# A change to a kernel

A Trainium2 kernel in raw Bass. Each change is traced through the code before it is run; then its result is given, and at the end why.

## The inputs

From the reference program:

~~~python
D_MODEL = 1024
BATCH = 1
SEQ = 256
DEPTH = 2
D_MIX = D_MODEL
SB_HEAD_DIM = 64
SB_HEADS = (D_MIX // 2) // SB_HEAD_DIM
SB_WIDTH = SB_HEADS * SB_HEAD_DIM
SB_BLOCK = 128
GLA_HEADS = 4
GLA_DV = (D_MIX // 2) // GLA_HEADS
GLA_DK = GLA_DV // 2
GLA_K_WIDTH = GLA_HEADS * GLA_DK
GLA_V_WIDTH = GLA_HEADS * GLA_DV
GLA_RANK = 16
GLA_GATE_NORM = 16.0
GLA_CHUNK = 64
D_IN_PROJ = 3 * SB_WIDTH + 2 * GLA_K_WIDTH + 2 * GLA_V_WIDTH + GLA_RANK
N_GROUPS = 4
EXPERTS_PER_GROUP = 8
TOP_K_IN_GROUP = 2
D_EXPERT = 256
N_MOD = 6
EPS = 1e-6
MIX_WIDTH = D_MODEL
LRU_WIDTH = MIX_WIDTH // 2
LRU_BLOCKS = 8
LRU_BLOCK_DIM = LRU_WIDTH // LRU_BLOCKS
CONV_WIDTH = 4
LRU_C = 8.0
N_HEADS = 8
HEAD_DIM = (MIX_WIDTH - LRU_WIDTH) // N_HEADS
N_KV = 2
Q_PER_KV = N_HEADS // N_KV
NSA_WIDTH = N_HEADS * HEAD_DIM
KV_WIDTH = N_KV * HEAD_DIM
N_BRANCHES = 3
CMP_BLOCK = 32
CMP_STRIDE = 16
SEL_BLOCK = 64
SEL_TOPN = 16
WINDOW = 512
Q_BLOCK = 128
FORCE_BONUS = 1e4
NEG = -1e30
PEER_HEADS = 8
def setup_inputs(seed=0):
    out = dict(first_inputs(seed))
    for name, value in second_inputs(seed + 1).items():
        if name != "x":
            out[name + "_2"] = value
    return out
def setup_inputs(seed=0):
    import zlib
    import numpy as np
    out = dict(_drawn_inputs(seed))
    spreads = {}
    factors = {'norm_mix': 2.733,
     'b_gk': 2.932,
     'q_gain': 8.0,
     'k_gain': 4.769,
     'gla_gain': 4.872,
     'b_router_grp': 11.707,
     'b_router_exp': 3.533,
     'lru_ba_2': 28.909,
     'lru_bx_2': 8.0,
     'cmp_pos_k_2': 30.392,
     'cmpk_b1_2': 48.414,
     'cmpk_b2_2': 64.0,
     'cmp_pos_v_2': 4.316,
     'cmpv_b1_2': 6.258,
     'cmpv_b2_2': 4.376,
     'gn_lru_g_2': 14.565,
     'gn_nsa_g_2': 15.355}
    for name, (base, spread) in spreads.items():
        noise = np.random.default_rng([zlib.crc32(name.encode()), seed]).standard_normal(out[name].shape)
        drawn = base * np.exp(spread * noise) if base else spread * noise
        out[name] = __import__('jax').numpy.asarray(drawn.astype(out[name].dtype))
    for name, factor in factors.items():
        out[name] = (out[name] * factor).astype(out[name].dtype)
    return out
~~~

## The kernel

This version passes the check below. Parts that the changes do not touch are left out, as marked.

~~~python
import itertools
import math
from contextlib import ExitStack
import numpy as np
import concourse.bass as bass
from concourse import mybir
F32 = mybir.dt.float32
U32 = mybir.dt.uint32
F32R = mybir.dt.float32r
ACT = mybir.ActivationFunctionType
ALU = mybir.AluOpType
AX = mybir.AxisListType
P = 128
D = 1024
KT = D // P
T = 256
TT = T // P
DEPTH = 2
NMOD = 6
SBH, SBD = 8, 64
# ... lines 21 to 28 left out
HD, NH, NKV, REP = 64, 8, 2, 4
# ... lines 30 to 32 left out
PH, PK, TOPK = 8, 128, 16
LN_EPS = 1e-5
ALPHA = (2 * DEPTH) ** 0.25
NEG = -1e30
SLOT = 1024
RING = 4
RING_AT = 32768
# ... lines 40 to 46 stand in the diff
MOE_PAIRS = 3 * (NE - EPG)
MOE_RAW = 6
BIG_TILES = 2
TILES = BIG_TILES + NG - 1
SLOTS_N = TILES * P
W2_IN, W2_OUT, W2_Q = 20, 8, 16
P_ORDER = [0, 1, 4, 5, 8, 9, 6, 7, 2, 3]
W2_ORDER = [*(2 * j + q for j in P_ORDER for q in range(2)), *range(W2_IN, W2_IN + W2_OUT)]
OUT_BANK = (4, 5, 0, 1)
EARLY, EARLY_1, LATE = 32, 17, 4
EARLY_PARTS = (EARLY - LATE) // 4
GDEEP = 8
PEER_SLOTS = 2 * PK - EARLY
# ... lines 60 to 90 left out
def split_order():
    order = [(0, 0), (0, 1), (0, 2), (1, 0), (1, 1), (1, 2)]
# ... lines 93 to 100 left out
def load_order(order):
    order = list(order)
    for turn in SHARED:
        rest = [pair for pair in order if pair not in ((turn, 0), (turn, 1))]
        at = max(rest.index((turn - 2, 2)) + 1, order.index((turn, 1)) - 1)
        order = rest[:at] + [(turn, 0), (turn, 1)] + rest[at:]
# ... lines 107 to 125 left out
C2, C2_N = _layout([
    ("b_in", W2_IN), ("conv_w", 16), ("conv_b", LT), ("lru_ba", LT), ("lru_bx", LT), ("lam", LT), ("gn_lru", LT),
# ... lines 128 to 131 left out
X2, X2_N = _layout([("w1k", CMPW), ("w1v", CMPW), ("w2k", 2 * HD), ("w2v", HD), ("wa", LT * P), ("wx", LT * P)])
SEMS = """x_load cst_load col_load row_load slot_done ada_used ada_acc ada_ps csilu pair_evac x_ready x_part norm_sq
norm_ss norm_rs scaled chunk_ok aux1_load glr_mm glr_ev gkz_mm gkz_ev sbv_ev gv_ev qk_sq qk_ss qk_rs qkn z_mm zm_ok
ln_ok lf_ok suf_mm arg_ok w_ok pv_mm outa_ev gl_ln gl_b gl_e1 gl_e2 gl_prod kend_mm kend_ev kv_mm states sc_mm
# ... lines 136 to 144 stand in the diff
    with ctx:
        def sb(name, shape, dt=F32):
            return ctx.enter_context(nc.sbuf_tensor(name, shape, dt))
        S = {n: ctx.enter_context(nc.semaphore(n)) for n in SEMS}
        slot_ready = [ctx.enter_context(nc.semaphore(f"slot_ready{i}")) for i in range(RING)]
# ... lines 150 to 160 left out
        ring = slots(RING_AT, RING)
# ... lines 162 to 174 left out
        PS = ctx.enter_context(nc.psum_tensor("PS", [P, 8, 512], F32))
# ... lines 176 to 181 left out
        def c2(l, name, j=0, n=None):
            o, m = C2[name]
            return col2[:, l, o + j:o + (m if n is None else j + n)]
        def area(names, at=0):
            got = {}
            for name, dims in names:
                n = int(np.prod(dims))
                v = arena[:, at:at + n]
                if len(dims) == 2:
                    v = v.rearrange("p (a b) -> p a b", b=dims[1])
                if len(dims) == 3:
                    v = v.rearrange("p (a b c) -> p a b c", b=dims[1], c=dims[2])
                got[name] = v
                at += n
            assert at <= ARENA, at
            return got
        ident, ones = cc("ident"), cc("ones")
        ADA = area([("ring", (3, D)), ("acc", (NMOD, D))], RING_AT + 4 * SLOT)
        ADA_SLOT = [ADA["ring"][:, n] for n in range(3)] + [arena[:, ADA_AT + D * n:ADA_AT + D * n + D] for n in range(3)]
        M = area([
# ... lines 202 to 235 left out
        N = area([
            ("p", (W2_IN, T)), ("wtm", (KT, TMW)), ("x2", (X2_N,)), ("vtm", (TT, 4 * HD)), ("gt", (TT, 3 * NH)),
            ("gth", (TT, 3, NH)), ("xc", (LT, T)), ("r", (LT, T)), ("i", (LT, T)), ("a0", (LT, T)), ("a1", (LT, T)),
            ("u", (LT, T)), ("gg", (LT, T)), ("lam", (6, LT)), ("blk", (2, CB // 2, 2 * NC)), ("gel", (2, 2 * NC)),
            ("gvr", (P,)), ("kc", (2 * NC,)), ("vcz", (4, HD)), ("cs", (TT, NH, 32)), ("ct", (4, P)), ("st", (3, TT * NH)),
            ("s0", (NH, T)), ("pt", (6 * NH, P)),
            ("tab", (TAB_N - 384,)),
        ])
        N["mix"] = arena[:, 5120:7168].rearrange("p (a b) -> p a b", b=T)
        N["ynsa"] = N["a0"]
        N["sq"] = arena[:, RING_AT + 6 * SLOT:RING_AT + 8 * SLOT].rearrange("p (a b) -> p a b", b=T)
        s0 = N["s0"].rearrange("p a b -> p (a b)")
# ... lines 248 to 254 stand in the diff
            ("eq", (2, 4 * TOPK * TOPK)), ("ab", (TT, 2, PH * TOPK)), ("sm", (TT, PH)), ("gate", (TT, PH * TOPK)),
            ("iu", (TT, 2 * PH, TOPK)), ("ciu", (TT, PH * TOPK)), ("hlu", (2, 2, TT * TOPK)),
        ])
        for name in ("iu", "ciu", "hlu"):
            Q[name] = Q[name].bitcast(U32)
        GT = arena[:, 0:T * PK].rearrange("p (b t) -> p b t", t=T)
        early = arena[:, RING_AT + 4 * SLOT:RING_AT + 4 * SLOT + (EARLY - LATE) * T].rearrange("p (b t) -> p b t", t=T)
        hw = h[:].rearrange("p a b -> p (a b)")
        ebT, gT = hw[:, 0:2 * T].rearrange("p (a b) -> p a b", b=T), hw[:, 2 * T:3 * T]
# ... lines 264 to 267 left out
        x_lo, x_hi = x_lh[:, 0], x_lh[:, 1]
# ... lines 269 to 279 left out
        BASE, _ = slot_base()
        BASE_SPLIT = {s: BASE[s] + W2_Q + EARLY for s in plan if s[0] == "peer"}
# ... lines 282 to 288 left out
        PAIR, at = {}, 0
# ... lines 290 to 292 left out
        SIDX = {s: i for i, s in enumerate(plan)}
# ... lines 294 to 298 left out
        LN = {s: i for i, s in enumerate([s for s in plan if s[0] in ("nsa", "peer")])}
# ... lines 300 to 329 left out
        def _(sp):
# ... lines 331 to 366 left out
            def peer(l):
# ... lines 368 to 479 left out
        def _(act):
            A = nc.scalar.activation
            def root(s, rs, bank, eps):
                act.wait_ge(S["norm_ss"], SIDX[s] + 1)
                A(rs, PS[:, bank, 0:T], ACT.Ln, scale=1.0 / D, bias=eps)
                act.drain()
                A(rs, rs, ACT.Exp, scale=-0.5).then_inc(S["norm_rs"], 1)
# ... lines 487 to 507 left out
            def mix(l):
# ... lines 509 to 512 left out
                dst = [M["qk"][:, 0:2], M["qk"][:, 2:4], M["qk"][:, 4:6], M["qk"][:, 6:8], M["gqk"][:, 0:2],
# ... lines 514 to 577 left out
            def moe(l):
# ... lines 579 to 582 left out
                def weights_hi(turn, p):
                    n = MOE_AT[turn, p]
                    for q in range(2):
                        m = 2 * n + q
                        act.wait_ge(raw_sem(m), raw_count(l, m))
                        dst = dn_hi[:, turn % 2, q] if p == 2 else gu_hi[:, turn % 2, 2 * p + q]
# ... lines 589 to 609 left out
                for u in range(NU + 3):
# ... lines 611 to 621 left out
                    if 1 <= u <= NU:
# ... lines 623 to 626 left out
                        if MU[u - 1][0] in SHARED:
                            A(hht_plain[:, (u - 1) % 2], turned, ACT.Copy).then_inc(S["hht_hi"], 1)
                        else:
                            A(hht_hi[:, (u - 1) % 2], turned, ACT.Copy).then_inc(S["hht_hi"], 1)
                    if u - 3 >= 0:
                        turn, place, e, tile = MU[u - 3]
                        if (place, e) in ((0, EPG - 1), (NG - 1, EPG - 2)):
                            act.wait_ge(S["dn_mm"], u0 + u - 3 + 1)
                            r, b = (tile, 2 * tile) if place == 0 else (BIG_TILES, 4)
                            A(yb_hi[:, r], PS[:, b:b + 2, :].rearrange("p a b -> p (a b)"), ACT.Copy).then_inc(S["yb_hi"], 1)
# ... lines 637 to 646 left out
                        weights_hi(MU[u][0] + 2, 1)
                    if 0 <= u - 3 < NU and MU_LAST[MU[u - 3][0]] == u - 3 and (MU[u - 3][0] + 2, 2) in MOE_AT:
                        act.wait_ge(S["dn_mm"], u0 + u - 3 + 1)
# ... lines 650 to 662 stand in the diff
                return PS[:, b, :].rearrange("p (a b) -> p a b", b=T)
            def nsa(l):
                n0, p0, s = BASE["nsa", l], PAIR["nsa", l], SIDX["nsa", l]
# ... lines 666 to 668 left out
                A(lam[:, 0], c2(l, "lam"), ACT.Abs)
                act.drain()
                A(lam[:, 1], lam[:, 0], ACT.Exp, scale=-1.0).then_inc(S["lam_e"], 1)
                def evac(j):
                    act.wait_ge(S["slot_done"], n0 + 2 * j + 2)
# ... lines 674 to 676 left out
                    last.then_inc(S["pair_evac"], 1)
                def exps(u):
# ... lines 679 to 683 left out
                    last.then_inc(S["att_exp"], 1)
                def turned(u):
                    o, b = unit_heads(u)[2], unit_bank(u)
                    act.wait_ge(S["att_t"], NUN * l + u + 1)
                    A(N["pt"][:, o:o + NH], PS[:, b:b + 2, :].rearrange("p a (b c) -> p (a b) c", c=P), ACT.Copy).then_inc(S["att_tev"], 1)
                def heads_out(t):
                    act.wait_ge(S["nsa_mm"], TT * l + t + 1)
                    A(N["ynsa"][:, :, P * t:P * t + P], PS[:, t, :].rearrange("p (a b) -> p a b", b=P), ACT.Copy)
                    return A(N["sq"][:, 4:8, P * t:P * t + P], PS[:, t, :].rearrange("p (a b) -> p a b", b=P), ACT.Square)
                def rms(q, bank):
# ... lines 694 to 700 stand in the diff
                act.wait_ge(S["ri_mm"], l + 1)
                for q, (buf, name) in enumerate((("r", "lru_ba"), ("i", "lru_bx"))):
                    for t in range(LT):
                        last = A(N[buf][:, t], PS[:, 4 + 2 * q + t // 2, T * (t % 2):T * (t % 2) + T], ACT.Sigmoid, bias=c2(l, name, t, 1))
                last.then_inc(S["ri_ev"], 1)
                act.wait_ge(S["tm_mm"], l + 1)
                A(N["vtm"], PS[:, 2:4, 0:4 * HD], ACT.Copy)
# ... lines 708 to 714 left out
                A(N["u"], N["a1"], ACT.Sqrt).then_inc(S["sqrt_ok"], 1)
# ... lines 716 to 750 left out
                A(N["sq"][:, 0:4], N["u"], ACT.Square).then_inc(S["g_sq"], 1)
                heads_out(0)
                rms(0, 3)
                heads_out(1).then_inc(S["g_sq"], 1)
                rms(1, 2)
                layer_norm(l, 0)
            def peer(l):
                n0, p0 = BASE["peer", l], PAIR["peer", l]
                for j in range(PH + 1):
                    if j < PH:
                        act.wait_ge(S["slot_done"], n0 + 2 * j + 2)
                        A(Q["pq"][:, 2 * j:2 * j + 2], bank_pair((p0 + j) % 4), ACT.Copy).then_inc(S["pair_evac"], 1)
                    if j:
                        hd = j - 1
                        act.wait_ge(S["ps_mm"], PH * l + hd + 1)
                        A(Q["s"][:, :, 2 * hd:2 * hd + 2], PS[:, 4 + hd % 4, :].rearrange("p (t c k) -> p t c k", t=TT, c=2),
                          ACT.Copy).then_inc(S["ps_ev"], 1)
                n0 += W2_Q
                def early_gelu(e):
                    act.wait_ge(S["slot_done"], n0 + e + 1)
                    A(early[:, e], PS[:, 2 + e % 2, 0:T], ACT.Gelu_apprx_tanh).then_inc(S["gelu_ok"], 1)
                for e in range(EARLY_1 - 3):
                    early_gelu(e)
                act.wait_ge(S["pk_top"], l + 1)
                A(Q["cv"], Q["cv"], ACT.Exp).then_inc(S["pk_exp"], 1)
# ... lines 776 to 782 stand in the diff
                    A(GT[:, :, 4 * g:4 * g + 4], PS[:, 4 + g % 4, :].rearrange("p (t b) -> p b t", b=PK), ACT.Copy).then_inc(S["g_ev"], 1)
                def one_hot(i):
                    if i >= GDEEP:
                        act.wait_ge(S["pt_mm"], T * l + i - GDEEP + 1)
                    ob = OB[:, i % GDEEP]
                    A(ob, cc("iota"), ACT.Abs, scale=-1.0, bias=ebT[:, 1, i:i + 1])
                    act.drain()
                    A(ob, ob, ACT.Relu, scale=-1.0, bias=1.0).then_inc(S["pt_b"], 1)
# ... lines 791 to 802 left out
                def late_gelu(j):
                    e = EARLY - LATE + j
                    act.wait_ge(S["slot_done"], n0 + e + 1)
                    if j >= 2:
                        act.wait_ge(S["ag_ok"], (EARLY_PARTS + LATE) * l + EARLY_PARTS + j - 1)
                    A(pb[:, j % 2], PS[:, 4 + j, 0:T], ACT.Gelu_apprx_tanh).then_inc(S["gelu_ok"], 1)
                def first_hi(n):
                    act.wait_ge(S["ag_ok"], (EARLY_PARTS + LATE) * l + min(2 * n + 2, EARLY_PARTS))
# ... lines 811 to 823 left out
                def step(i, first):
                    for j in range(PEER_STEP):
                        for c in range(2):
                            split_hi(("peer", l), EARLY + 2 * j + c, i, 2)
                        act.wait_ge(S["slot_done"], n0 + 1 if first and j == 0 else n0 + 2 * (PEER_STEP * i + j))
                        act.wait_ge(S["pw_ok"], PK * l + EARLY + PEER_STEP * i + j - 1)
                        A(pb[:, j % 2], PS[:, 4 + j, 0:T], ACT.Copy).then_inc(S["up_lo"], 1)
                        act.wait_ge(S["up_sum"], (PK - EARLY) * l + PEER_STEP * i + j + 1)
                        A(pb[:, j % 2], pb[:, j % 2], ACT.Gelu_apprx_tanh).then_inc(S["gelu_ok"], 1)
# ... lines 833 to 843 stand in the diff
            fns = {"mix": mix, "moe": moe, "nsa": nsa, "peer": peer}
            for kind, l in plan:
                fns[kind](l)
        @block.vector
        def _(dve):
# ... lines 849 to 882 left out
            def mix(l):
# ... lines 884 to 904 left out
                d, src, dst = 1, b0, b1
                while d < CHUNK:
# ... lines 907 to 909 left out
                    src, dst, d = dst, src, 2 * d
# ... lines 911 to 957 left out
                for c in range(NCH - 1):
                    for hh in range(GH):
                        o, q = GDK * (hh % 2), hh // 2
                        b, c0 = 6 - 2 * (c % 2), T * (c // 2)
# ... lines 962 to 995 left out
            def moe(l):
# ... lines 997 to 1120 left out
                for u in range(NU + 3):
# ... lines 1122 to 1144 left out
                    if 0 <= u - 3 < NU:
# ... lines 1146 to 1148 left out
                        if (place, e) in ((0, EPG - 1), (NG - 1, EPG - 2)):
                            r, b = (tile, 2 * tile) if place == 0 else (BIG_TILES, 4)
                            dve.wait_ge(S["yb_hi"], (BIG_TILES + 1) * l + r + 1)
                            V.tensor_tensor(yb_lo[:, r], PS[:, b:b + 2, :].rearrange("p a b -> p (a b)"), yb_hi[:, r].bitcast(F32),
                                            ALU.subtract).then_inc(S["yb_lo"], 1)
# ... lines 1154 to 1156 left out
                        last = V.scalar_tensor_tensor(x[:, k], PS[:, j, T * (k % 2):T * (k % 2) + T],
                                                      mods[:, l, 40 + k:41 + k], x[:, k], ALU.mult, ALU.add)
                    last.then_inc(S["x_part"], 1)
# ... lines 1160 to 1172 stand in the diff
                dve.wait_ge(S["lam_e"], l + 1)
                V.tensor_scalar(lam[:, 2], lam[:, 1], 2.0, None, ALU.add)
                V.memset(N["gvr"], 0.0)
# ... lines 1176 to 1178 left out
                V.reciprocal(lam[:, 3], lam[:, 2])
# ... lines 1180 to 1193 left out
                for j in range(2):
                    dve.wait_ge(S["pair_evac"], p0 + j + 1)
# ... lines 1196 to 1247 left out
                    V.tensor_tensor(sv, sv, bc(ast[:, 2, 0:nh], nk), ALU.mult).then_inc(S["p_ok"], 1)
# ... lines 1249 to 1294 left out
                V.tensor_tensor(csv, csv, bc(st[:, 0], NC), ALU.subtract).then_inc(S["cs_max"], 1)
# ... lines 1296 to 1305 left out
                dve.wait_ge(S["pair_evac"], p0 + 10)
                V.tensor_tensor(N["u"], N["xc"], N["gg"], ALU.mult).then_inc(S["ylru_ok"], 1)
                dve.wait_ge(S["g_rs"], 2 * l + 1)
                for t in range(LT):
                    last = V.scalar_tensor_tensor(N["mix"][:, t], N["u"][:, t], c2(l, "gn_lru", t, 1), N["rs"][:, 0:T], ALU.mult, ALU.mult)
                last.then_inc(S["mix2_ok"], 1)
                dve.wait_ge(S["g_rs"], 2 * l + 2)
                for t in range(LT):
# ... lines 1314 to 1325 stand in the diff
                v, iu, wk = Q["v"], Q["iu"], Q["wk"]
                def top16(rows):
                    for val, _, src, _ in rows:
# ... lines 1329 to 1340 left out
                for hd in range(PH):
                    dve.wait_ge(S["ps_ev"], PH * l + hd + 1)
# ... lines 1343 to 1402 left out
                    V.tensor_tensor(GT[:, e], GT[:, e], early[:, e], ALU.mult).then_inc(S["ag_ok"], 1)
# ... lines 1404 to 1407 left out
                    V.tensor_tensor(lo, f, hi.bitcast(F32), ALU.subtract).then_inc(S["pw_ok"], 1)
# ... lines 1409 to 1411 left out
                    V.tensor_tensor(GT[:, e], GT[:, e], pb[:, j % 2], ALU.mult).then_inc(S["ag_ok"], 1)
# ... lines 1413 to 1415 left out
                for b in range(EARLY):
                    if b < LATE:
                        late(b)
                    if b >= 2:
                        dve.wait_ge(S["slot_done"], n0 + b - 1)
                    share(GT[:, b], b)
                    split_lo(("peer", l), b)
                    if 0 <= b - RING < KT:
# ... lines 1424 to 1426 left out
                        V.tensor_tensor(x_lo[:, k], x[:, k], x_hi[:, k].bitcast(F32), ALU.subtract).then_inc(S["xs_ok"], 1)
                n0 += EARLY
                def step(i, first):
                    for j in range(PEER_STEP):
# ... lines 1431 to 1434 left out
                        dve.wait_ge(S["up_lo"], (PK - EARLY) * l + PEER_STEP * i + j + 1)
                        V.tensor_tensor(f, f, PS[:, 4 + j, T:2 * T], ALU.add).then_inc(S["up_sum"], 1)
                        dve.wait_ge(S["gelu_ok"], PK * l + b + 1)
                        dve.wait_ge(S["slot_done"], n0 + j - 1 if first and j < 2 else n0 + 2 * (PEER_STEP * i + j) - 1)
                        g = GT[:, b] if isinstance(b, int) else GT[:, bass.ds(b, 1)].rearrange("p b t -> p (b t)")
                        V.tensor_tensor(f, f, g, ALU.mult)
                        dve.drain()
                        share(f, j)
# ... lines 1443 to 1456 stand in the diff
            for kind, l in plan:
                fns[kind](l)
# ... lines 1459 to 1468 stand in the diff
            def wait_split(s, m, i=0, per=0):
                pe.wait_ge(S["lo_done"], SPLIT[s] + m - BASE_SPLIT[s] + 1 + RING * per * i)
            def parts(m, c0, c1):
                return w_hi[:, m % RING, c0:c1], w_lo[:, m % RING, c0:c1]
            def ada_steps(l, m0, m1, bank):
                pe.wait_ge(S["ada_acc"], 3 * l + min(m1, 3))
                for j in range(KT * m0, KT * m1):
                    last = mm(PS[:, bank, j:j + 1], ADA["acc"][:, j // KT, P * (j % KT):P * (j % KT) + P], ones[:, 0:1], start=True, stop=True)
# ... lines 1477 to 1482 left out
            def squares(s, sq, j, bank=7):
                pe.wait_ge(S["norm_sq"], 4 * SIDX[s] + j + 1)
                for k in (2 * j, 2 * j + 1):
                    last = mm(PS[:, bank, 0:T], ones, sq[:, k], start=k == 0, stop=k == KT - 1)
                if j == 3:
                    last.then_inc(S["norm_ss"], 1)
            def pairs(n0, p0, n, rhs, ready=None):
                for j in range(n):
                    if p0 + j >= 4:
                        pe.wait_ge(S["pair_evac"], p0 + j - 3)
# ... lines 1493 to 1502 left out
            def mixed(l):
                n0, p0, half = BASE["mix", l] + W1_IN, PAIR["mix", l] + 8, KT // 2
# ... lines 1505 to 1536 left out
            def mix(l):
# ... lines 1538 to 1577 left out
                def heads(g):
                    w = M[f"z{g}"]
                    pe.wait_ge(S["w_ok"], 2 * l + g + 1)
                    for i in range(4):
                        hh = 4 * g + 2 * (i % 2) + i // 2
                        o, c0 = SBD * (hh % 2), T * (i % 2)
# ... lines 1584 to 1624 left out
                for c in range(NCH - 1):
                    r0, t = CHUNK * (c % 2), c // 2
                    b, c0 = 6 - 2 * (c % 2), T * (c // 2)
# ... lines 1628 to 1636 left out
                for hh in range(GH):
                    o, q = GDK * (hh % 2), hh // 2
                    for t in range(TT):
                        r = 2 * hh + t
                        b, c0 = r // 4, P * (r % 4)
                        chunks = [c for c in (2 * t, 2 * t + 1) if c]
                        rs = 4 * (hh % 2) + hh // 2 * 2 + t
# ... lines 1644 to 1661 left out
            def scatter_first(l):
                pe.wait_ge(S["yb_lo"], (BIG_TILES + 1) * l + BIG_TILES)
                for k in range(KT):
                    dst = PS[:, k // 2, T * (k % 2):T * (k % 2) + T]
# ... lines 1666 to 1672 left out
            def moe(l):
# ... lines 1674 to 1681 left out
                for k in range(KT):
                    pe.wait_ge(S["chunk_ok"], KT * SIDX[s] + k + 1)
                    for t in range(TT):
                        last = mm(PS[:, 6, 64 * t:64 * t + NG + NE], h[:, k, P * t:P * t + P], E["wr"][:, k], start=False, stop=k == KT - 1,
                                  skip_group_check=True)
# ... lines 1687 to 1705 left out
                def gather(n):
                    ks, cols = gathered_part(n)[0]
                    tiles = slice(0, BIG_TILES) if n < 2 else slice(BIG_TILES, TILES)
                    for p, part in enumerate((tok_hi, tok_lo)):
                        for t in range(TT):
# ... lines 1711 to 1713 left out
                            for i, k in enumerate(range(ks.start, ks.stop)):
                                if n < 2:
                                    dst = PS[:, k // 2, T * (k % 2):T * (k % 2) + T]
                                else:
                                    dst = PS[:, (4, 0, 2, 4)[n - 2] + i, 0:SLOTS_N - T]
                                first_ = p == 0 and t == 0 and (n >= 2 or k % 2 == 0)
                                last = mm(dst, part[:, t, P * k:P * k + P], sel[:, t, tiles], start=first_, stop=p == 1 and t == TT - 1,
                                          skip_group_check=True)
# ... lines 1722 to 1737 left out
                for u in range(NU + 2):
                    if u < NU:
                        turn, place, e, tile = MU[u]
                        b, c0 = turn % 2, P * tile
# ... lines 1742 to 1753 left out
                        dst = PS[:, 6 + u % 2, :].rearrange("p (a c) -> p a c", c=P)
# ... lines 1755 to 1780 left out
                    if u == 1:
                        pe.wait_ge(S["ga_lo"], GA_N * (l + 1))
                        for i in range(TILES):
                            for t in range(TT):
                                c0 = T * i + P * t
                                last = nc.tensor.transpose(PS[:, c0 // 512, c0 % 512:c0 % 512 + P], sel[:, t, i].bitcast(F32), ident)
                        last.then_inc(S["rt_pe"], 1)
                    if u >= 2:
# ... lines 1789 to 1800 left out
                        for f in range(FT):
                            for q in range(2):
# ... lines 1803 to 1810 left out
                                last = mm3(PS[:, b0 + q, :], (hht_hi[:, r, f], hht_lo[:, r, f]),
# ... lines 1812 to 1816 left out
                for k in range(KT):
                    for part in (yb_hi, yb_lo):
                        last = mm(PS[:, k // 2, T * (k % 2):T * (k % 2) + T], part[:, BIG_TILES, P * k:P * k + P], selT[:, TILES - 1],
# ... lines 1820 to 1835 stand in the diff
                    o, n = X2[name]
                    return N["x2"][0:rows, o:o + n]
                def gates():
# ... lines 1839 to 1884 left out
                def scores(u):
# ... lines 1886 to 1893 left out
                    for hp in range(nh):
                        hh = 2 * hp + par if t else 2 * (hp % 4) + hp // 4
                        o, j, g = HD * (hh % 2), hh // 2, hh // REP
                        c0 = hp * nk
# ... lines 1898 to 1900 left out
                def turn(u):
                    b = unit_bank(u)
                    pe.wait_ge(S["p_ok"], NUN * l + u + 1)
                    for i in range(NH):
                        last = nc.tensor.transpose(PS[:, b + i // 4, P * (i % 4):P * (i % 4) + P], N["sv"][u][:, P * i:P * i + P], ident)
                    last.then_inc(S["att_t"], 1)
                def heads(t, brs):
                    for hh in range(NH):
                        par, j, g = hh % 2, hh // 2, hh // REP
                        dst = PS[HD * par:HD * par + HD, t, P * j:P * j + P]
                        if 0 in brs:
                            mm(dst, N["vcz"][:, j], N["ct"][:, 2 * t + par], start=j == 0, stop=False, skip_group_check=True)
                        for br in brs:
                            at_ = 3 * NH * br + (NH if t else 0)
                            for kt in range(t + 1):
                                last = mm(dst, N["vtm"][:, kt, HD * (2 * br + g):HD * (2 * br + g) + HD],
                                          N["pt"][:, at_ + (4 * par + j) * (t + 1) + kt], start=False, stop=br == 1 and kt == t,
                                          skip_group_check=True)
                    if 1 in brs:
                        last.then_inc(S["nsa_mm"], 1)
                def sums(q, bank):
                    pe.wait_ge(S["g_sq"], 2 * l + q + 1)
                    for t in range(LT):
                        last = mm(PS[:, bank, 0:T], ones, N["sq"][:, 4 * q + t], start=t == 0, stop=t == LT - 1)
                    last.then_inc(S["g_ss"], 1)
# ... lines 1926 to 1934 stand in the diff
                    j, q = i // 2, i % 2
                    if q == 0 and p0 + j >= 2:
                        pe.wait_ge(S["pair_evac"], p0 + j - 1)
                    wait_slot(pe, n0 + i)
                    for k in range(KT):
                        if i == 0:
                            wait_x(pe, ("nsa", l), k)
                        last = mm(PS[:, j % 2, T * q:T * q + T], ring[:, (n0 + i) % RING, P * k:P * k + P], x[:, k],
                                  start=k == 0, stop=k == KT - 1)
                    last.then_inc(S["slot_done"], 1)
# ... lines 1945 to 1974 left out
                pe.wait_ge(S["pair_evac"], p0 + 9)
                pe.wait_ge(S["att_tev"], NUN * l + 4)
                heads(0, (0, 1))
                sums(0, 3)
# ... lines 1979 to 1984 stand in the diff
                sums(1, 2)
# ... lines 1986 to 2001 stand in the diff
                    pe.wait_ge(S["pair_evac"], p0 + hd + 1)
                    if hd >= 4:
                        pe.wait_ge(S["ps_ev"], PH * l + hd - 3)
# ... lines 2005 to 2008 left out
                    last.then_inc(S["ps_mm"], 1)
                for j in pairs(n0, p0, W2_Q // 2, x, ("peer", l)):
                    if j:
                        pe.wait_ge(S["sk_load"], 16 * (l + 1))
# ... lines 2013 to 2015 left out
                def early_up(e, k):
                    if k == 0:
                        if e >= 2:
                            pe.wait_ge(S["gelu_ok"], PK * l + e - 1)
                        wait_slot(pe, n0 + e)
                    last = mm(PS[:, 2 + e % 2, 0:T], ring[:, (n0 + e) % RING, P * k:P * k + P], x[:, k], start=k == 0, stop=k == KT - 1)
                    if k == KT - 1:
                        last.then_inc(S["slot_done"], 1)
# ... lines 2024 to 2036 left out
                pe.wait_ge(S["ps_ev"], PH * (l + 1))
                for i in range(T):
                    if i % 4 == 0 and i >= 16:
                        pe.wait_ge(S["g_ev"], T // 4 * l + i // 4 - 3)
                    pe.wait_ge(S["pt_a"], T * l + i + 1)
                    if i % 4 == 3:
                        pe.wait_ge(S["pt_b"], T // 4 * l + i // 4 + 1)
                    mm(PS[:, 4 + i // 4 % 4, P * (i % 4):P * (i % 4) + P], OA[:, i % GDEEP], OB[:, i % GDEEP], start=True, stop=True)\
                        .then_inc(S["pt_mm"], 1)
                    if gate_product(i):
                        early_up(*gate_product(i))
                for j in range(LATE):
                    e = EARLY - LATE + j
                    pe.wait_ge(S["g_ev"], T // 4 * (l + 1) - LATE + j + 1)
                    wait_slot(pe, n0 + e)
                    for k in range(KT):
                        last = mm(PS[:, 4 + j, 0:T], ring[:, (n0 + e) % RING, P * k:P * k + P], x[:, k], start=k == 0, stop=k == KT - 1)
                    last.then_inc(S["slot_done"], 1)
                n0 = BASE_SPLIT["peer", l]
                def up(n, j, b, i=0, per=0):
                    pe.wait_ge(S["gelu_ok"], PK * l + b - 3)
                    wait_split(("peer", l), n, i, per)
                    for k in range(KT):
                        mm(PS[:, 4 + j % 4, :], parts(n, P * k, P * k + P)[0], x_lh[:, :, k], start=k == 0, stop=False)
# ... lines 2061 to 2076 stand in the diff
                    up(n, j, EARLY + j)
                    n += 1
                    if j:
                        down(n, j - 1, EARLY + j - 1)
                        n += 1
                with pe.Fori(1, (PK - EARLY) // PEER_STEP) as i:
                    for j in range(PEER_STEP):
                        m, b = n + 2 * j - 8, PEER_STEP * i + (EARLY + j)
# ... lines 2085 to 2104 stand in the diff
                fns[kind](l)
def _cst():
    c, tab = np.zeros((P, CST_N), np.float32), np.zeros((P, TAB_N), np.float32)
    def put(name, v):
# ... lines 2109 to 2111 left out
    put("ident", (i == j).astype(np.float32))
# ... lines 2113 to 2116 left out
    before = np.where(i < j, 0.0, NEG)
# ... lines 2118 to 2221 left out
~~~

## The check

Each version is built for the chip and then run in the instruction-level simulator with its race detector on. The run must end, and the outputs must be finite and agree with the reference within bounds. A version can fail by a data race, a semaphore race, a deadlock, NaN or inf, wrong values, a read of memory that it has not written, or a refusal by the build. The simulator fills memory that was never written with NaN and refuses most reads of bytes that still belong to an earlier tile. The race detector takes semaphore waits and drains, with what follows from them, as order. Queue order serves between TensorE's matmuls and transposes, except in the row-tile case below; on another engine it does not order a compute instruction's write after an earlier compute instruction's read, whatever the distance. It also counts as data races, when nothing orders them, two engines on one PSUM bank and 32-partition quadrant, reads included; two matmuls from different row tiles of one tiling mode into one bank and quadrant; and two Pool instructions in which different Q7 cores both read or both write the same 16 partitions, the cores being counted from each operand's start partition. A wait on an engine's compute instruction covers its earlier compute instructions. Most reads of SBUF or PSUM bytes last written under another tensor's name are refused, padding included.

## Change 1, to the kernel above

~~~diff
--- before.py
+++ after.py
@@ -40,7 +40,7 @@
 ARENA = RING_AT + 13824
 TMW = 2 * NKV * HD + NH * 3
 W1_IN, W1_OUT = 24, 8
-LN_BANK = (6, 0)
+LN_TURN = ((6, 7, 4, 5), (4, 5, 6, 7))
 W1_ORDER = [*range(16), *range(20, 24), *range(16, 20), *range(24, 32)]
 ADA_FIRST, ADA_REST = 2 * KT, (NMOD - 2) * KT
 ADA_RING, ADA_AT, ADA_HEAD = 6, 29440, 10
@@ -136,9 +136,9 @@
 sc_ok o_mm o_sq o_ss o_rs grs mixb_ok rt_load rt_pe rt_dve rt_exp tok_hi tok_lo ga_hi ga_lo
 st_ev mo_hi mo_lo up_mm silu_ok hh_ok tr_mm hht_hi hht_lo dn_mm ys_ev yb_hi yb_lo pair_gu pair_dn tm_load x2_load pads_zero tm_mm tm_ev xc_ok ri_mm ri_ev lam_e loga th_ok u_in sqrt_ok
 ylru_ok blk_ok cmp_mm cmp_ev cc_mm cs_max cs_exp cs_ok ct_ev att_mm att_max
-att_exp gvr_ok att_t att_tev nsa_mm g_sq g_ss g_rs mix2_ok ln_mu ln_c sk_load
-ps_mm ps_ev pk_ci pk_ab pk_exp pk_top pk_t pk_tev pt_a pt_b pt_mm g_ev y2t z2_ok pk_ok p_ok ag_ok gelu_ok up_lo up_sum pw_ok tab_load hi_done
-lo_done xs_ok y2_ev out_st""".split()
+att_exp gvr_ok att_t att_tev nsa_mm g_sq g_ss g_rs mix2_ok ln_z ln_var ln_rs ln_n ln_t sk_load
+ps_mm ps_ev pk_ci pk_ab pk_exp pk_top pk_t pk_tev pt_a pt_b pt_mm g_ev pk_ok p_ok ag_ok gelu_ok up_lo up_sum pw_ok tab_load hi_done
+lo_done xs_ok out_st""".split()
 def program(nc, a, out, plan=None, dumps=None):
     plan = plan or [("mix", 0), ("moe", 0), ("mix", 1), ("moe", 1), ("nsa", 0), ("peer", 0), ("nsa", 1), ("peer", 1)]
     ctx = ExitStack()
@@ -248,7 +248,11 @@
         N["sv"] = [s0[:, 0:SLOT], s0[:, SLOT:], *(arena[:, RING_AT + n * SLOT:RING_AT + (n + 1) * SLOT] for n in (4, 5, 9, 10))]
         N["ast"] = arena[:, RING_AT + 8 * SLOT:RING_AT + 8 * SLOT + 18 * NH].rearrange("p (u a b) -> p u a b", u=6, b=NH)
         N["rs"] = N["blk"].rearrange("p a m c -> p (a m c)")[:, 0:2 * T]
-        L_ = area([("sq", (KT, T)), ("rs", (T,)), ("y", (TT, D))], 16384)
+        L_ = area([("y", (TT, D))], 16384)
+        ln_st = sb("ln_st", [P, TT, 12])
+        ln_mv = sb("ln_mv", [P, TT, 4])
+        def ln_bank(q, t, half):
+            return 2 * t + half if q else OUT_BANK[2 * half + t]
         Q = area([
             ("sk", (2, PK)), ("pq", (2 * PH, T)), ("s", (TT, 2 * PH, PK)), ("wk", (4, PK)), ("v", (TT, 2 * PH, TOPK)),
             ("si", (TT, 2 * PH, TOPK)), ("cand", (4, TOPK * TOPK)), ("wk2", (4, TOPK * TOPK)), ("cv", (TT, PH * TOPK)),
@@ -650,13 +654,12 @@
                         weights_hi(MU[u - 3][0] + 2, 2)
             def layer_norm(l, q):
                 s = ("peer" if q else "nsa", l)
-                for j in range(4):
-                    act.wait_ge(S["ln_c"], 4 * LN[s] + j + 1)
-                    A(L_["sq"][:, 2 * j:2 * j + 2], x[:, 2 * j:2 * j + 2], ACT.Square).then_inc(S["norm_sq"], 1)
-                root(s, L_["rs"], LN_BANK[q] + 1, LN_EPS)
+                A(ln_mv[:, 0, 2:3], ones[:, 0:1], ACT.Sqrt)
+                act.wait_ge(S["ln_var"], LN[s] + 1)
+                A(ln_mv[:, :, 1], ln_mv[:, :, 1], ACT.Sqrt, bias=LN_EPS / ALPHA ** 2).then_inc(S["ln_rs"], 1)
                 for k in range(KT):
-                    act.wait_ge(S["scaled"], KT * SIDX[s] + k + 1)
-                    A(x[:, k], x[:, k], ACT.Identity, scale=c2(l, f"ln{q + 1}_g", k, 1), bias=c2(l, f"ln{q + 1}_b", k, 1))\
+                    act.wait_ge(S["ln_t"], KT // 2 * LN[s] + k // 2 + 1)
+                    A(x[:, k], PS[:, LN_TURN[q][k // 2], T * (k % 2):T * (k % 2) + T], ACT.Identity, scale=c2(l, f"ln{q + 1}_g", k, 1), bias=c2(l, f"ln{q + 1}_b", k, 1))\
                         .then_inc(S["chunk_ok"], 1)
                 act.drain().then_inc(S["x_ready"], 1)
             def bank_pair(b):
@@ -694,7 +697,7 @@
                     act.wait_ge(S["g_ss"], 2 * l + q + 1)
                     A(N["rs"][:, T * q:T * q + T], PS[:, bank, 0:T], ACT.Ln, scale=1.0 / 512, bias=LN_EPS)
                     act.drain()
-                    A(N["rs"][:, T * q:T * q + T], N["rs"][:, T * q:T * q + T], ACT.Exp, scale=-0.5).then_inc(S["g_rs"], 1)
+                    A(N["rs"][:, T * q:T * q + T], N["rs"][:, T * q:T * q + T], ACT.Exp, scale=-0.5, bias=-math.log(ALPHA)).then_inc(S["g_rs"], 1)
                 evac(0)
                 evac(1)
                 evac(2)
@@ -776,7 +779,7 @@
                 for e in range(EARLY_1 - 3, EARLY_1 - 1):
                     early_gelu(e)
                 act.wait_ge(S["pk_t"], l + 1)
-                A(gT, PS[:, 1, 0:T], ACT.Copy)
+                A(gT, PS[:, 1, 0:T], ACT.Copy, scale=1.0 / ALPHA)
                 A(ebT, PS[:, 0, :].rearrange("p (b c) -> p b c", c=T), ACT.Copy).then_inc(S["pk_tev"], 1)
                 def g_evac(g):
                     act.wait_ge(S["pt_mm"], T * l + 4 * g + 4)
@@ -833,11 +836,6 @@
                 step(0, True)
                 with act.Fori(1, (PK - EARLY) // PEER_STEP) as i:
                     step(i, False)
-                act.wait_ge(S["slot_done"], BASE_SPLIT["peer", l] + PEER_SLOTS)
-                for q in range(2):
-                    for t in range(TT):
-                        last = A(L_["y"][:, t, 512 * q:512 * q + 512], PS[:, 2 * t + q, :], ACT.Copy)
-                    last.then_inc(S["y2_ev"], 1)
                 layer_norm(l, 1)
             act.wait_ge(S["col_load"], 48)
             A(csil[:], ccol[:], ACT.Silu).then_inc(S["csilu"], 1)
@@ -1160,13 +1158,30 @@
                 dve.drain().then_inc(S["x_ready"], 1)
             def layer_norm(l, q):
                 s = ("peer" if q else "nsa", l)
-                dve.wait_ge(S["ln_mu"], LN[s] + 1)
-                for j in range(4):
-                    V.scalar_tensor_tensor(x[:, 2 * j:2 * j + 2], PS[:, LN_BANK[q], 0:T].unsqueeze(1).to_broadcast([P, 2, T]), -1.0 / D,
-                                           x[:, 2 * j:2 * j + 2], ALU.mult, ALU.add).then_inc(S["ln_c"], 1)
-                dve.wait_ge(S["norm_rs"], SIDX[s] + 1)
-                for k in range(KT):
-                    V.tensor_tensor(x[:, k], x[:, k], L_["rs"], ALU.mult).then_inc(S["scaled"], 1)
+                order = ((0, 0), (0, 1), (1, 0), (1, 1)) if q else ((0, 0), (1, 0), (0, 1), (1, 1))
+                for i, (t, half) in enumerate(order):
+                    if q and i < 3:
+                        dve.wait_ge(S["ln_z"], 5 * l + 2 + i + 1)
+                    elif q:
+                        dve.wait_ge(S["slot_done"], BASE_SPLIT[s] + PEER_SLOTS)
+                    elif t == 0:
+                        dve.wait_ge(S["ln_z"], 5 * l + half + 1)
+                    else:
+                        dve.wait_ge(S["slot_done"], BASE[s] + W2_IN + 4 * half + 4)
+                    V.bn_stats(ln_st[:, t, 6 * half:6 * half + 6], PS[:, ln_bank(q, t, half), :])
+                    if half:
+                        dve.drain()
+                        last = V.bn_aggr(ln_mv[:, t, 0:2], ln_st[:, t])
+                last.then_inc(S["ln_var"], 1)
+                dve.wait_ge(S["ln_rs"], LN[s] + 1)
+                V.reciprocal(ln_mv[:, :, 3], ln_mv[:, :, 1])
+                dve.drain()
+                for half in range(2):
+                    for t in range(TT):
+                        V.tensor_scalar(L_["y"][:, t, 512 * half:512 * half + 512], PS[:, ln_bank(q, t, half), :],
+                                        ln_mv[:, t, 0:1], ln_mv[:, t, 3:4], ALU.subtract, ALU.mult).then_inc(S["ln_n"], 1)
+                if not q:
+                    dve.drain().then_inc(S["pair_evac"], 4)
             def nsa(l):
                 n0, p0 = BASE["nsa", l], PAIR["nsa", l]
                 p, xc, lam = N["p"], N["xc"], N["lam"]
@@ -1314,12 +1329,6 @@
                     last = V.scalar_tensor_tensor(N["mix"][:, 4 + t], N["ynsa"][:, t], c2(l, "gn_nsa", t, 1), N["rs"][:, T:2 * T],
                                                   ALU.mult, ALU.mult)
                 last.then_inc(S["mix2_ok"], 1)
-                for j in range(4):
-                    dve.wait_ge(S["slot_done"], n0 + W2_IN + 2 * j + 2)
-                    V.scalar_tensor_tensor(x[:, 2 * j:2 * j + 2], x[:, 2 * j:2 * j + 2], ALPHA,
-                                           PS[:, OUT_BANK[j], :].rearrange("p (a b) -> p a b", b=T), ALU.mult, ALU.add)\
-                        .then_inc(S["pair_evac"], 1)
-                dve.drain()
                 layer_norm(l, 0)
             def peer(l):
                 n0 = BASE_SPLIT["peer", l]
@@ -1443,14 +1452,6 @@
                 step(0, True)
                 with dve.Fori(1, (PK - EARLY) // PEER_STEP) as i:
                     step(i, False)
-                dve.wait_ge(S["slot_done"], BASE_SPLIT["peer", l] + PEER_SLOTS - 1)
-                V.tensor_tensor(x[:], x_hi.bitcast(F32), x_lo.bitcast(F32), ALU.add)
-                dve.drain()
-                for j in range(4):
-                    dve.wait_ge(S["y2t"], 4 * l + j + 1)
-                    V.scalar_tensor_tensor(x[:, 2 * j:2 * j + 2], x[:, 2 * j:2 * j + 2], ALPHA,
-                                           PS[:, 4 + j, :].rearrange("p (b c) -> p b c", c=T), ALU.mult, ALU.add).then_inc(S["z2_ok"], 1)
-                dve.drain()
                 layer_norm(l, 1)
             fns = {"mix": mix, "moe": moe, "nsa": nsa, "peer": peer}
             dve.wait_ge(S["cst_load"], 16)
@@ -1459,10 +1460,10 @@
         @block.tensor
         def _(pe):
             mm = nc.tensor.matmul
-            def mm3(dst, w, m, start, stop):
-                mm(dst, w[0], m[0], start=start, stop=False)
-                mm(dst, w[0], m[1], start=False, stop=False)
-                return mm(dst, w[1], m[0], start=False, stop=stop)
+            def mm3(dst, w, m, start, stop, skip=False):
+                mm(dst, w[0], m[0], start=start, stop=False, skip_group_check=skip)
+                mm(dst, w[0], m[1], start=False, stop=False, skip_group_check=skip)
+                return mm(dst, w[1], m[0], start=False, stop=stop, skip_group_check=skip)
             def filler(n, bank):
                 for _ in range(n):
                     mm(PS[:, bank, 0:P], ident, ones, start=True, stop=True)
@@ -1820,16 +1821,22 @@
                                   start=False, stop=True, skip_group_check=True)
                     if k % 2:
                         last.then_inc(S["rt_pe"], 1)
-            def means(l, q, j):
+            def residual(q, half):
+                for t in range(TT):
+                    for k in range(4 * half, 4 * half + 4):
+                        mm(PS[:, ln_bank(q, t, half), P * (k % 4):P * (k % 4) + P], x[:, k, P * t:P * t + P], ident,
+                           start=k % 4 == 0, stop=False, is_transpose=True, skip_group_check=True)
+            def normed(l, q):
                 s = ("peer" if q else "nsa", l)
-                if q:
-                    pe.wait_ge(S["z2_ok"], 4 * l + j + 1)
-                else:
-                    pe.wait_ge(S["pair_evac"], PAIR[s] + 10 + j + 1)
-                for k in (2 * j, 2 * j + 1):
-                    last = mm(PS[:, LN_BANK[q], 0:T], ones, x[:, k], start=k == 0, stop=k == KT - 1)
-                if j == 3:
-                    last.then_inc(S["ln_mu"], 1)
+                filler(9, 7)
+                for k in range(KT):
+                    if k % 4 == 0:
+                        pe.wait_ge(S["ln_n"], 4 * LN[s] + 2 * (k // 4) + 2)
+                    for t in range(TT):
+                        c0 = T * (k % 2) + P * t
+                        last = nc.tensor.transpose(PS[:, LN_TURN[q][k // 2], c0:c0 + P], L_["y"][:, t, P * k:P * k + P], ident)
+                    if k % 2:
+                        last.then_inc(S["ln_t"], 1)
             def nsa(l):
                 n0, p0, s = BASE["nsa", l], PAIR["nsa", l], SIDX["nsa", l]
                 def w(name, rows=P):
@@ -1926,9 +1933,14 @@
                 def out_half(i, c):
                     n = n0 + W2_IN + i
                     wait_slot(pe, n)
-                    for k in range(4 * c, 4 * c + 4):
-                        last = mm(PS[:, OUT_BANK[i // 2], T * (i % 2):T * (i % 2) + T], ring[:, n % RING, P * k:P * k + P], N["mix"][:, k],
-                                  start=k == 0 and i % 2 == 0, stop=k == KT - 1, skip_group_check=True)
+                    c0 = P * (i % 4)
+                    for t in range(TT):
+                        for k in range(4 * c, 4 * c + 4):
+                            last = mm(PS[:, ln_bank(0, t, i // 4), c0:c0 + P], N["mix"][:, k, P * t:P * t + P],
+                                      ring[:, n % RING, P * k:P * k + P], start=False, stop=k == KT - 1 and i % 4 == 3,
+                                      skip_group_check=True)
+                        if c and t == 0 and i % 4 == 3:
+                            last.then_inc(S["ln_z"], 1)
                     if c:
                         last.then_inc(S["slot_done"], 1)
                 for i in range(W2_IN):
@@ -1979,6 +1991,7 @@
                 pe.wait_ge(S["pair_evac"], p0 + 10)
                 pe.wait_ge(S["att_tev"], NUN * l + 6)
                 heads(1, (0, 1))
+                residual(0, 0)
                 pe.wait_ge(S["mix2_ok"], 2 * l + 1)
                 out_half(0, 0)
                 out_half(1, 0)
@@ -1986,16 +1999,12 @@
                 out_half(2, 0)
                 out_half(3, 0)
                 pe.wait_ge(S["mix2_ok"], 2 * l + 2)
+                residual(0, 1)
                 for i in range(W2_OUT):
                     if i >= RING:
                         out_half(i, 0)
                     out_half(i, 1)
-                    if i % 2 and i > 1:
-                        means(l, 0, i // 2 - 1)
-                means(l, 0, 3)
-                for j in range(4):
-                    squares(("nsa", l), L_["sq"], j, LN_BANK[0] + 1)
-                filler(9, 2)
+                normed(l, 0)
             def peer(l):
                 n0, p0, s = BASE["peer", l], PAIR["peer", l], SIDX["peer", l]
                 def scores(hd):
@@ -2061,16 +2070,21 @@
                     for k in range(KT):
                         last = mm(PS[:, 4 + j % 4, T:2 * T], parts(n, P * k, P * k + P)[1], x_hi[:, k], start=False, stop=k == KT - 1)
                     last.then_inc(S["slot_done"], 1)
-                def down(n, j, b, i=0, per=0, start=False, stop=False):
+                def down(n, j, b, i=0, per=0, stop=False):
                     pe.wait_ge(S["pw_ok"], PK * l + b + 1)
                     wait_split(("peer", l), n, i, per)
                     for t in range(TT):
                         for q in range(2):
                             last = mm3(PS[:, 2 * t + q, :], (pw_hi[:, j % 2, P * t:P * t + P], pw_lo[:, j % 2, P * t:P * t + P]),
-                                       parts(n, 512 * q, 512 * q + 512), start, stop)
+                                       parts(n, 512 * q, 512 * q + 512), False, stop, skip=True)
+                            if stop and t + q < 2:
+                                last.then_inc(S["ln_z"], 1)
                     last.then_inc(S["slot_done"], 1)
+                pe.wait_ge(S["gelu_ok"], PK * l + EARLY - LATE)
+                residual(1, 0)
+                residual(1, 1)
                 for b in range(EARLY):
-                    down(n0 + b, b, b, start=b == 0)
+                    down(n0 + b, b, b)
                 n = n0 + EARLY
                 pe.wait_ge(S["xs_ok"], KT * (l + 1))
                 for j in range(PEER_STEP):
@@ -2085,20 +2099,7 @@
                         up(m, j, b, i, 2)
                         down(m + 1, j + PEER_STEP - 1, b - 1, i, 2)
                 down(n0 + PEER_SLOTS - 1, PEER_STEP - 1, PK - 1, stop=True)
-                for k in range(KT):
-                    if k % 4 == 0:
-                        pe.wait_ge(S["y2_ev"], 2 * l + k // 4 + 1)
-                    for t in range(TT):
-                        last = nc.tensor.transpose(PS[:, 4 + k // 2, T * (k % 2) + P * t:T * (k % 2) + P * t + P],
-                                                   L_["y"][:, t, P * k:P * k + P], ident)
-                    if k % 2:
-                        last.then_inc(S["y2t"], 1)
-                for j in range(4):
-                    means(l, 1, j)
-                for j in range(4):
-                    squares(("peer", l), L_["sq"], j, LN_BANK[1] + 1)
-                if l + 1 < DEPTH:
-                    filler(9, 2)
+                normed(l, 1)
             pe.wait_ge(S["cst_load"], 16)
             fns = {"mix": mix, "moe": moe, "nsa": nsa, "peer": peer}
             for kind, l in plan:
~~~

### Trace

1. Hunks in order.
- `LN_BANK` becomes `LN_TURN`, banks 6,7,4,5 (nsa) and 4,5,6,7 (peer).
- `SEMS` drops `ln_mu ln_c y2t z2_ok y2_ev`; adds `ln_z ln_var ln_rs ln_n ln_t`.
- `L_` keeps only `y` at arena words 16384..18432; new `ln_st` (24 words), `ln_mv` (8 words), `ln_bank`.
- ACT `layer_norm`: a dummy Sqrt, one Sqrt on the variances, then x from the transposed banks.
- ACT `rms` gains bias -ln(ALPHA); `gT` gains scale 1/ALPHA; the `y2_ev` copies go.
- DVE `layer_norm`: statistics from PSUM, reciprocal, `y`, and a drain adding 4 to `pair_evac`. The residual additions go.
- PE: `mm3` skip flag; `residual`, `normed` replace `means`; `out_half` is token-major; `down` loses its start; the tail of `peer` goes.

2. Scaling. The old value was z = ALPHA·x + f. The new PSUM value is v = x + f/ALPHA, so z = ALPHA·v. Normalising v needs eps/ALPHA², and the Sqrt has `bias=LN_EPS / ALPHA ** 2`. In nsa both halves of `mix` carry `N["rs"]`, and both `rms(0, 3)` and `rms(1, 2)` pass through the changed Exp: exp(-0.5·ln(..) - ln ALPHA) = rs/ALPHA. In peer the gates `gT` are scaled once and enter GT linearly. Are gates inside the Gelu? No: `GT[:, e]` multiplies `early[:, e]` after Gelu. The algebra holds.

3. Layout of `out_half`. Old: stationary weight, moving mix, giving features by tokens. New: stationary `N["mix"][:, k, P*t:..]`, moving the 128 weight columns, giving tokens by features. i=0 goes to banks 4 (t=0) and 5 (t=1), column 0; i=3 to column 384; i=4 to banks 0 and 1, column 0; i=7 to column 384. `residual(0, half)` puts x chunk k at column 128·(k%4) of the same banks. k=3 and i=3 coincide.

4. Written bits. `residual` has start only at k%4==0, clearing the bank's bits; k=1..3 find clear bits and overwrite their own columns. Could a transpose clear or skip bits? The Trainium skill's PSUM page gives that behaviour for 1- and 2-byte elements, and says an fp32 transpose did set the bits; the old matmuls take x beside the unsplit fp32 ring, and nothing printed makes it narrow. Later `start=False` matmuls then add. The same holds for `down`: each 512-column write meets four transposed chunks. `down` b=0 no longer starts, so x survives.

5. Bank ownership in nsa. `residual(0, 0)` writes 4 and 5 before `mix2_ok`, where the old first write came after it. Who could still read 4 or 5? The preceding waits are `pair_evac` p0+10 and `att_tev` 6; turn u waits `p_ok`, so all six units' DVE and ACT work is behind the sixth evacuation. `ri_ev` is earlier on ACT. The following rms reads use banks 3 and 2. `residual(0, 1)` writes banks 0 and 1, which ACT reads in `heads_out`. It waits `mix2_ok` 2l+2, which follows g_rs 2, sums(1,2), g_sq 2 and thus both `heads_out`. Closed.

6. Bank ownership in peer. `residual(1, ..)` writes 0..3. ACT reads 2 and 3 in `early_gelu`, 28 times (EARLY - LATE). `pe.wait_ge(S["gelu_ok"], PK * l + EARLY - LATE)` covers them. Banks 0 and 1 are read before `pk_tev`, and every `g_evac` awaited by the late ups is later on ACT. Does this wait deadlock? The 28 early products are already issued, and late Gelus need only the late ups, issued before this wait, and DVE products, not `down`. No cycle appears in the printed lines.

7. Why did the old DVE rebuild x from x_hi + x_lo? Possibly x is reused or rounded; those lines are left out. The residual now reads x directly after the late ups, which read the same x. DVE still reads x for `x_lo` at b=4..11; at b=4 it waits for `slot_done` n0+3, hence after the residual. Any overwrite of x following those reads is thus behind the residual.

8. `ln_z` counts. nsa increments at i=3 and i=7 with c=1, t=0: two. peer increments at (0,0), (0,1), (1,0) of the stopping `down`: three. That is 5 per l, matching `5*l+half+1` and `5*l+2+i+1`. For l=1, nsa waits 6 and 7, peer 8, 9, 10. The t=1 reads wait `slot_done` BASE+20+4 and +8, exactly slots 3 and 7. Peer's last waits BASE_SPLIT+224, the final `down`. No bank is read while still written: nsa PE moves from 4,5 to 0,1; peer PE moves upward one bank at a time.

9. DVE chain. For nsa: stats(0,0), (1,0), (0,1), drain, aggr t=0, (1,1), drain, aggr t=1 with `ln_var`. Both 6-word halves are complete before each aggregation. ACT's Sqrt waits `ln_var`; DVE waits `ln_rs`, takes the reciprocal into column 3, drains, then uses columns 0 and 3 as same-dtype scalars. Column 2 is touched only by the dummy Sqrt. Population variance of 1024 values matches the old 1/D. One PSUM input per instruction is legal.

10. `y` at 16384 overlaps GT rows 64..71 in peer. GT's last DVE read is `V.tensor_tensor(f, f, g, ALU.mult)`, followed by `dve.drain()`, and further drains come before `y`. In nsa the LRU operands may lie there; their reads precede the same drains, and PE is done at the last slot. The old `sq` used the same words in this phase. DMA gates are in left-out lines.

11. `normed`. `filler(9, 7)` precedes `ln_n`: in peer, bank 7's DVE read precedes `up_sum` and `pw_ok`, already waited by the last `down`; in nsa, units are finished. k=0..3 wait for ln_n 4LN+2. For nsa they write 6 and 7 while DVE reads 0 and 1; k=4..7 write 4 and 5 after 4LN+4. For peer 4..7 are separate from 0..3. `ln_t` gives 4 per norm, matching `KT // 2 * LN[s] + k // 2 + 1`: first 1, middle 2, last 4. ACT reads one finished bank while PE fills another. x readers are finished through the chain PE, DVE, PE, ACT.

12. `pair_evac`. Four single increments become one of 4, total p0+14 as before. Peer's first pair waits p0(peer)-3, met only by this jump, after DVE read banks 0 and 1. Is 4 legal on a drain? The Trainium skill states compute semaphores go by 1; whether the builder refuses another amount is not shown. ACT's next increment needs PE's pair, so it is ordered. Increments of the dropped `norm_ss`, `norm_rs`, `norm_sq`, `scaled` matter only for later sites; mix and moe are SIDX 0..3, all before nsa and peer. Hidden SP waits cannot be checked.

13. Immediate biases -ln(ALPHA) and eps/ALPHA² are new constants. Earlier calls pass `bias=LN_EPS` and `bias=1.0`; how a float becomes an operand is left out.

14. Weighing. No fault is established. The riskiest access is the residual transposed into banks 0..3 in peer, closed by the `gelu_ok` wait together with the late `g_ev` waits; next is accumulation on transposes, closed by the start at k%4==0. The remaining doubt lies in the increment of 4, the new bias constants and left-out DMA gates. The forecast is a pass.

Verdict before the run: it passes the check (chance of passing: 77 in 100).

### Result

The version passed the check. It also gave the right result on a Trainium2 chip.

## Why change 1 passed

A near version failed with a data race:

~~~text
PsumBankConflict: PSUM bank conflict (core 0): PE WRITE(PS) and the earlier Activation READ(PS) both use PSUM bank 2, partitions 0-31, and nothing orders them: the earlier instruction is Activation instruction #703 and engine PE is only synchronized with Activation instructions through #702.
Prior Instruction I-5362 : ACT Activation wait:S[ln_t]>=1 out=[dt.float32@x_set+256:[[2048, 128], [1, 256]]] in=[dt.float32@PS_set+1280:[[4096, 128], [1, 256]], dt.float32@col2_set+69:[[254, 128], [1, 1]], dt.float32@col2_set+61:[[254, 128], [1, 1]], 0] func=ActivationFunctionType.Identity  update:S[chunk_ok]++1
[cut]
~~~

From that version to this one:

~~~diff
--- before.py
+++ after.py
@@ -41,5 +41,5 @@
 TMW = 2 * NKV * HD + NH * 3
 W1_IN, W1_OUT = 24, 8
-LN_TURN = ((2, 3, 6, 7), (4, 5, 6, 7))
+LN_TURN = ((6, 7, 4, 5), (4, 5, 6, 7))
 W1_ORDER = [*range(16), *range(20, 24), *range(16, 20), *range(24, 32)]
 ADA_FIRST, ADA_REST = 2 * KT, (NMOD - 2) * KT
@@ -1461,8 +1461,8 @@
         def _(pe):
             mm = nc.tensor.matmul
-            def mm3(dst, w, m, start, stop):
-                mm(dst, w[0], m[0], start=start, stop=False)
-                mm(dst, w[0], m[1], start=False, stop=False)
-                return mm(dst, w[1], m[0], start=False, stop=stop)
+            def mm3(dst, w, m, start, stop, skip=False):
+                mm(dst, w[0], m[0], start=start, stop=False, skip_group_check=skip)
+                mm(dst, w[0], m[1], start=False, stop=False, skip_group_check=skip)
+                return mm(dst, w[1], m[0], start=False, stop=stop, skip_group_check=skip)
             def filler(n, bank):
                 for _ in range(n):
@@ -1829,5 +1829,5 @@
             def normed(l, q):
                 s = ("peer" if q else "nsa", l)
-                filler(9, LN_TURN[q][3])
+                filler(9, 7)
                 for k in range(KT):
                     if k % 4 == 0:
@@ -2077,5 +2077,5 @@
                         for q in range(2):
                             last = mm3(PS[:, 2 * t + q, :], (pw_hi[:, j % 2, P * t:P * t + P], pw_lo[:, j % 2, P * t:P * t + P]),
-                                       parts(n, 512 * q, 512 * q + 512), False, stop)
+                                       parts(n, 512 * q, 512 * q + 512), False, stop, skip=True)
                             if stop and t + q < 2:
                                 last.then_inc(S["ln_z"], 1)
~~~

The easiest place to break is the handover from the nsa norm to the peer products. ACT's `layer_norm` reads each transposed chunk from `LN_TURN` and raises `chunk_ok` once per chunk. PE can therefore start peer work on chunk 0 while ACT still reads the bank of chunk 1.

The near version used `(2, 3, 6, 7)` for nsa. Its message shows Activation #703 reading `PS_set+1280`, which is bank 2 at column 256, and writing `x_set+256`, chunk 1. PE was ordered only through #702. The PE write is not named; likely it is peer's first pair. Pairs rotate over banks 0 to 3, and the `pair_evac` wait covers DVE's reads, not this ACT read.

The passing `LN_TURN = ((6, 7, 4, 5), ...)` moves the reads out of those four banks. Peer first writes bank 4 and above in its scores, behind `pe.wait_ge(S["pair_evac"], p0 + hd + 1)`. That increment stands after all of `layer_norm` on ACT.

With the new tuple, `filler(9, LN_TURN[q][3])` would have written nsa bank 5, which DVE still reads for `y`. `filler(9, 7)` avoids it. The deciding rule is the check's: two engines on one bank and quadrant need an order, reads included. The Trainium skill's PSUM page says the same of the chip.

The trace in hindsight. The forecast was right.

Step 11 came nearest: it cleared the bank order inside `normed`. Neither it nor step 12 followed ACT's reads of `LN_TURN` into the first peer pairs. Step 12 took up that pair but closed only DVE's reads of banks 0 and 1. Step 14 then named the peer residual as the riskiest access, so the real risk stayed unclosed.

The result settles the doubts of steps 12 and 13: the increment of 4 and the constant biases are accepted. The accumulation of step 4 gives right values in the simulator and on the chip. Steps 7, 10 and 12 left rounding of x, DMA gates and SP waits to left-out lines; this build passes with them.

To carry over. When a norm's output is read from PSUM and released chunk by chunk, check the next phase's first PE writes against the banks that ACT has still to read, since a per-chunk semaphore covers only the chunks already counted.
